# A change to a kernel

A Trainium2 kernel in raw Bass. Each change is traced through the code before it is run; then its result is given, and at the end why.

## The inputs

From the reference program:

~~~python
D_MODEL = 1024
BATCH = 1
SEQ = 512
DEPTH = 1
MIX_WIDTH = D_MODEL
POOL_WIDTH = D_MODEL // 4
POOL_WINDOWS = (2, 4, 8, 16)
POOL_GROUP = POOL_WIDTH // len(POOL_WINDOWS)
HEAD_DIM = 64
ATTN_WIDTH = MIX_WIDTH - POOL_WIDTH
N_HEADS = ATTN_WIDTH // HEAD_DIM
DILATED_CONFIGS = ((128, 1), (512, 4), (2048, 16))
BLOCK = 128
ROPE_THETA = 10000.0
IN_WIDTH = POOL_WIDTH + 3 * ATTN_WIDTH
_FF_RAW = -(-8 * D_MODEL // 3)
D_FF = ((_FF_RAW + 255) // 256) * 256
EPS = 1e-6
DEPTH_2 = 2
CHUNK = 64
N_MIXERS = 2
RET_HEADS = 4
RET_QK_DIM = 256
RET_V_DIM = 512
RET_IN = 2 * RET_HEADS * RET_QK_DIM + 2 * RET_HEADS * RET_V_DIM
SB_HEADS = 16
SB_HEAD_DIM = D_MODEL // SB_HEADS
SB_QBLOCK = 128
FFN_HIDDEN = -(-(8 * D_MODEL) // (3 * 256)) * 256
N_RET = (DEPTH_2 + 1) // 2
N_SB = DEPTH_2 // 2
_drawn_inputs = setup_inputs
def setup_inputs(seed=0):
    out = dict(first_inputs(seed))
    for name, value in second_inputs(seed + 1).items():
        if name != "x":
            out[name + "_2"] = value
    return out
def setup_inputs(seed=0):
    import zlib
    import numpy as np
    out = dict(_drawn_inputs(seed))
    spreads = {}
    factors = {'mix_norm_2': 3.348,
     'ffn_norm_2': 4.622,
     'ret_out_norm_2': 7.667,
     'sb_q_norm_2': 99.496,
     'sb_k_norm_2': 99.315}
    for name, (base, spread) in spreads.items():
        noise = np.random.default_rng([zlib.crc32(name.encode()), seed]).standard_normal(out[name].shape)
        drawn = base * np.exp(spread * noise) if base else spread * noise
        out[name] = __import__('jax').numpy.asarray(drawn.astype(out[name].dtype))
    for name, factor in factors.items():
        out[name] = (out[name] * factor).astype(out[name].dtype)
    return out
~~~

## The kernel

This version passes the check below. Parts that the changes do not touch are left out, as marked.

~~~python
from contextlib import ExitStack
import numpy as np
import concourse.bass as bass
from concourse import mybir
P = 128
T = 512
D = 1024
DC = D // P
FF = 2816
FC = FF // P
HALF = FC // 2
SEVEN = (7, 8, 8)
# ... lines 13 to 19 left out
RET_H, RET_QT, RET_VT = 4, 2, 4
PAIRS3 = 8
TB = T // P
# ... lines 23 to 27 left out
LOG_EXP = "natural_log_exp_and_others"
# ... lines 29 to 47 left out
G_RET = G_POOL + POOL_TILES
G_Q = G_RET + RET_H * RET_VT
G_K = G_Q + 1
G_EPS = G_K + 1
G_COLS = G_EPS + 1
WIDE = 1280
T_AT = [0, 512, 1024, 896]
S_AT = [896, 1024, 512, 0]
def t_width(block):
    return T - P * block
def s_width(block):
    return P * (block + 1)
class Unit:
    def __init__(self, first, i=0, step=0):
# ... lines 62 to 64 left out
        self.first = first
# ... lines 66 to 74 left out
        self.eng, self.sem, self.base, self.n, self.start = eng, sem, 0, 0, 0
    def at(self, index, per, but=0):
        self.n = 0
        self.base = index * per + (self.start - but)
    def end(self, count=None):
# ... lines 80 to 86 left out
def build(nc, ins, out_t):
    ctx = ExitStack()
    with ctx:
        def alloc(stack, name, shape, dt=F32):
            return stack.enter_context(nc.sbuf_tensor(name, shape, dt))
        def sb(name, shape, dt=F32):
            return alloc(ctx, name, shape, dt)
        def sem(name):
            return ctx.enter_context(nc.semaphore(name))
        def scratch(tensors):
            with ExitStack() as stack:
                return [alloc(stack, *t) for t in tensors]
        X = sb("X", [P, DC, T])
        HH = sb("HH", [P, DC, T], F32R)
        HL = sb("HL", [P, DC, T], F32R)
# ... lines 102 to 104 left out
        RB = sb("RB", [P, T])
        ACC = sb("ACC", [P, T])
        SQ = scratch([(f"SQ{s}", [P, T]) for s in range(2)])
        ACCH, ACCL = scratch([("ACCH", [P, T], F32R), ("ACCL", [P, T], F32R)])
        sb("SQ_SPACE", [P, 2 * T])
        GAINS = sb("GAINS", [P, G_COLS])
        RBT = sb("RBT", [P, TB])
        IDENT = sb("IDENT", [P, P])
# ... lines 113 to 115 left out
        MH, _, ML, G1, SG, U1, _, F = scratch([
            ("MH", [P, FC, T], F32R), ("PAST_MH", [P, 128]), ("ML", [P, FC, T], F32R), ("G1", [P, T]), ("SG", [P, T]),
            ("U1", [P, T]), ("HD_SPACE", [P, T]), ("F", [P, DC, T])])
        TH, _, SH7, SL7, _, HD, _, S3, TL, R = scratch([
# ... lines 120 to 122 left out
        TB22, _, SUMS7, _, _, _, TSUM = scratch([
            ("TB22", [P, 4, T // 2]), ("UP_TO_SL7", [P, 6 * T + 16 + 28 * P]), ("SUMS7", [P, 28, P]), ("UP_TO_HD", [P, 112]),
            ("HD_TILES", [P, FC * T]), ("G1_TO_S3", [P, 4 * T]), ("TSUM", [P, 16, T // 2])])
        _, RAW3, WH3, _, WL3 = scratch([("TILES_H", [P, FC - 4, T]), ("RAW3", [P, DC, P]), ("WH3", [P, DC, P], F32R),
                                        ("TILES_L", [P, (FC - 2) * T + 128]), ("WL3", [P, DC, P], F32R)])
        _, RAW7 = scratch([("TILES_M1H", [P, DC * T]), ("RAW7", [P, DC, P])])
        _, RAW5 = scratch([("UP_TO_PR", [P, 26 * T]), ("RAW5", [P, DC, P])])
        _, RAW6 = scratch([("ALL_TILES", [P, 2 * FC * T + 128]), ("RAW6", [P, HALF, P])])
# ... lines 131 to 154 left out
        M2H, M2L, CS2, SN2, DECAY, QT2, KT2, SC2, _, O2, SG2, TA, TC, SH = scratch([
# ... lines 156 to 159 left out
        _, QL, KL, SL, VL = scratch([
            ("UP_TO_QT2", [P, 35 * T]), ("QL", [P, RET_QT, T], F32R), ("KL", [P, RET_QT, T], F32R),
            ("SL", [P, WIDE], F32R), ("VL", [P, TB, T], F32R)])
        _, VH, _, QH, KH = scratch([
# ... lines 164 to 184 stand in the diff
        SUMS = {1: 1, 3: 2, 5: 3, 6: 4, 7: 5}
        MEANS = {0: 1, 2: 2, 4: 3, 5: 4, 6: 5, 7: 6}
# ... lines 187 to 190 left out
        B = [ctx.enter_context(nc.psum_tensor(f"B{n}", [P, T], F32)) for n in range(8)]
# ... lines 192 to 255 left out
        s_act = sem("scalar_steps")
        def gain(base, c):
            return GAINS[:, bass.ds(c + base, 1)]
        def wait_unit(eng, u):
            eng.wait_ge(s_unit, u.index + 1)
        def split_hi(act, u, chunks):
            if not chunks:
                return
            raw, wh, _ = place(u, chunks)
            act.wait_ge(s_raw[u.s], u.m * 16 + 16)
            if isinstance(u.m, int) and u.index in OWN:
                act.wait_ge(s_unit, OWN_FREE[u.index])
            elif not (isinstance(u.m, int) and u.index < 2):
                act.wait_ge(s_hi_used, u.index + 1 - back(u))
            if isinstance(u.m, int) and u.index == 4:
                act.wait_ge(s_lo, 3)
            act.copy(wh, raw).then_inc(s_hi, 1)
        def use_unit(pe, u, bank, chunks, xh, xl, k0=0, start=True, stop=True, before=None):
# ... lines 274 to 279 left out
        def high_part(pe, u, bank, chunks, xh, xl, k0=0, start=True, halfway=None, at=DC // 2):
            wh = WH[u.s]
            pe.wait_ge(s_hi, u.index + 1)
# ... lines 283 to 288 stand in the diff
        def low_part(pe, u, bank, chunks, xh, k0=0, stop=True):
            wl = WL[u.s]
# ... lines 291 to 295 left out
        def start_unit(pe, u, bank, chunks, xh, xl, before, k0=0, start=True):
# ... lines 297 to 307 left out
        def some_chunks(pe, u, bank, which, xh, xl, before, weights=None):
# ... lines 309 to 317 left out
        def finish_unit(pe, u, bank, chunks, xh, xl, before, k0=0, stop=True, weights=None):
# ... lines 319 to 381 left out
        r_sum_lo = sem("r_sum_lo")
        r_mean = sem("r_mean_ready")
# ... lines 384 to 391 stand in the diff
        b_sqh = sem("b_squares_hi")
        b_sql = sem("b_squares_lo")
        b_mean = sem("b_qk_mean")
        b_rq = sem("b_qk_rnorm")
        b_qk = sem("b_qk_ready")
        b_vs = sem("b_v_scaled")
# ... lines 398 to 424 stand in the diff
                if isinstance(u.m, int) and (u.index in OWN or u.index in BACK):
                    sp.wait_ge(s_raw[u.s], u.m * 16)
                if not (isinstance(u.m, int) and (u.index < 2 or u.index in OWN)):
                    sp.wait_ge(s_lo, u.index + 1 - back(u))
                sp.dma_start(place(u, chunks)[0], source).then_inc(s_raw[u.s], 16)
            at = {False: 0, True: 0}
            first = 0
            for count, chunks, large in STRETCHES:
                stream = ins["w_large" if large else "w_small"].rearrange("u p (c n) -> u p c n", c=chunks)
                start = 0
                if first == 0:
                    sp.dma_start(GAINS[:], ins["gains"]).then_inc(s_gains, 16)
# ... lines 437 to 465 left out
                if first == U_RET:
                    for n in range(2):
                        load_unit(Unit(first + n), stream[at[large] + n], chunks)
                    start = 1
                if first == U_SB:
# ... lines 471 to 477 stand in the diff
                    start = (U_LAST - U_SB) // 2 + 1
                if start < count // 2:
                    with sp.Fori(start, count // 2) as i:
# ... lines 481 to 484 left out
            for c in range(DC - 1):
                sp.wait_ge(s_taken, 8 * 5 + c + 1)
                sp.dma_start(out_t[:, c, :], X[:, c, :]).then_inc(s_out, 16)
            sp.wait_ge(s_taken, 8 * 5 + DC)
            sp.dma_start(out_t[:, DC - 1, SECOND], X[:, DC - 1, SECOND]).then_inc(s_out, 16)
            sp.wait_ge(s_out, 16 * DC + 16)
        @block.gpsimd
        def _(pool):
# ... lines 493 to 508 left out
            for count, chunks in stretches:
# ... lines 510 to 530 left out
                if first == U_SB + 2:
                    pool.wait_ge(b_sql, 1)
                    split_lo(Unit(U_SB + 2), chunks)
                    pool.wait_ge(b_qk, 2)
                    split_lo(Unit(U_SB + 3), chunks)
                    start = 1
# ... lines 537 to 543 stand in the diff
                if start < count // 2:
# ... lines 545 to 549 left out
        def _(pe):
            def mean_of_sum(n):
                if n == 0:
                    pe.wait_ge(s_sq_used, DC)
                    pe.matmul(B[7][:], MEAN[:], ACC[:], start=True, stop=True).then_inc(s_mean, 1)
# ... lines 555 to 561 left out
            def last_by_halves(n, t, units, chunks, xh, xl, banks, means):
                outs = [(B[b][:, 0:T // 2], half) for b, half in zip(banks, (FIRST, SECOND))]
                mean_first, mean_second = (B[b][:, 0:T // 2] for b in means)
                for u in units[:-1]:
                    _, wh, wl = place(u, chunks)
# ... lines 567 to 578 left out
                _, wh, wl = place(u, chunks)
# ... lines 580 to 778 left out
            def some_out(b, which):
                if 0 in which:
                    if b == 0:
                        pe.wait_ge(a_vs, PAIRS1)
                    else:
                        pe.wait_ge(a_v, PAIRS1)
                some_chunks(pe, Unit(U_OUT1 + b), B[b][:], which, M1H, M1L, ready_m1)
# ... lines 786 to 914 left out
            def head_mean(h):
                if isinstance(h, int):
                    pe.wait_ge(r_acc, h * 3 + 3)
                    pe.matmul(B[7][:], MEAN[:], ACC[:], start=True, stop=True).then_inc(r_mean, 1)
                    return
                pe.wait_ge(r_sum_lo, h + 1)
                pe.matmul(B[7][:], MEANR[:], ACCH[:], start=True, stop=False)
                pe.matmul(B[7][:], MEANR[:], ACCL[:], start=False, stop=True).then_inc(r_mean, 1)
# ... lines 923 to 1069 left out
            def some_out(b, which):
                if 0 in which:
                    if b == 0:
                        pe.wait_ge(b_v, PAIRS3)
                    else:
                        pe.wait_ge(b_rq, PAIRS3 * 2)
                some_chunks(pe, Unit(U_OUT3 + b), B[b][:], which, M3H, M3L, ready_m3)
# ... lines 1077 to 1083 stand in the diff
                    pe.matmul(B[5][:], WH4[:, c, :], M3L[:, c, :], start=False, stop=False)
            def third_lo(which):
                pe.wait_ge(s_lo, U_LAST + 1)
                for c in which:
                    pe.matmul(B[5][:], WL4[:, c, :], M3H[:, c, :], start=False, stop=False)
            def finish_out(b):
                finish_unit(pe, Unit(U_OUT3 + b), B[b][:], DC, M3H, M3L, ready_m3)
            def stick_stage(j, jp, a, ap):
                u = None if j is None else Unit(U_SB + 3 * jp, j[1], 6)
                jj = None if j is None else j[0]
                first = isinstance(jj, int) and jj == 0
# ... lines 1095 to 1145 stand in the diff
                        pe.wait_ge(b_rq, jj * 2 + 1)
                    for sb_ in range(TB):
# ... lines 1148 to 1154 stand in the diff
                    pe.wait_ge(b_vs, jj + 1)
                    for tb in range(TB):
                        mm = pe.transpose(B[0][:, P * tb:P * tb + P], V3[:, P * tb:P * tb + P], IDENT[:])
                    mm.then_inc(b_vt, 1)
# ... lines 1159 to 1184 stand in the diff
                    finish_unit(pe, Unit(U_LAST), B[5][:], DC, M3H, M3L, ready_m3, weights=(WH4, WL4))
                else:
                    if first:
                        pe.wait_ge(s_taken, 8 * 4 - 1)
                        use_unit(pe, u, B[0][:], DC, HH, HL, before=ready_h(4))
                        mean_of_sum(6)
                    else:
# ... lines 1192 to 1212 stand in the diff
                        turn_v()
                        z(Z_ORDER[4:])
# ... lines 1215 to 1226 left out
        def _(act):
            EPSC = GAINS[:, G_EPS:G_EPS + 1]
# ... lines 1229 to 1242 left out
            def input_block(f):
                g_ffn = (G_FFN1, G_FFN2, G_FFN3)[f]
                for c in range(4):
                    act.activation(TB22[:, c, :], X[:, 4 + c, SECOND], ACT.Copy,
                                   scale=gain(g_ffn, 4 + c)).then_inc(t_b22, 1)
# ... lines 1248 to 1514 left out
                def copy_v():
                    act.wait_ge(a_vt, a + 1)
                    act.copy(VN1[:, ap, :, :], B[1][:].rearrange("p (t d) -> p t d", t=TB)).then_inc(a_v, 1)
# ... lines 1518 to 1578 left out
            def ret_head(h):
# ... lines 1580 to 1582 left out
                def copy_v(tb):
                    act.activation(VH[:, tb, :], B[tb][:], ACT.Copy, scale=RBT[:, tb:tb + 1]).then_inc(r_v, 1)
# ... lines 1585 to 1637 left out
            sum_hi(5)
# ... lines 1639 to 1697 stand in the diff
                        act.wait_ge(b_sql, jj * 2 + n)
                    act.activation(SQ3[:], QS[:, n, :], ACT.Square).then_inc(b_sq, 1)
                    act.wait_ge(b_sq, jj * 2 + n + 1)
                    if not (first and n == 0):
                        act.wait_ge(b_mean, jj * 2 + n)
                    act.copy(SQH[:], SQ3[:]).then_inc(b_sqh, 1)
                def mixed_hi(a):
# ... lines 1705 to 1767 stand in the diff
                stick_stage((i * 2 + 2, i + 1), 0, i * 2 + 1, 1)
                stick_stage((i * 2 + 3, i + 1), 1, i * 2 + 2, 0)
            last_hi()
            stick_stage(None, None, PAIRS3 - 1, 1)
# ... lines 1772 to 1779 left out
        def _(dve):
# ... lines 1781 to 1866 left out
                def weights(u):
                    dve.wait_ge(s_hi, u.index + 1)
                    dve.wait_ge(s_unit, u.index - 1)
                    raw, wh, wl = place(u)
                    dve.tensor_tensor(wl, raw, wh.bitcast(F32), ALU.subtract).then_inc(s_lo, 1)
# ... lines 1872 to 2182 left out
                def scale_v():
                    wait_unit(dve, u + 2)
                    if j:
                        dve.wait_ge(a_vt, j)
                    dve.tensor_tensor(V1[:], B[0][:], RB[:], ALU.mult).then_inc(a_vs, 1)
                def mixed_lo(a):
                    dve.wait_ge(s_m_hi, PAIR_DONE[a])
                    dst = a + POOL_TILES
                    dve.tensor_tensor(M1L[:, dst, :], B[7][:], M1H[:, dst, :].bitcast(F32),
                                      ALU.subtract).then_inc(s_m, 1)
# ... lines 2193 to 2293 left out
            def ret_head(h):
# ... lines 2295 to 2326 left out
                def scale(n, bank, dst, done):
# ... lines 2328 to 2378 left out
            rnorm(6)
            def stick_stage(j, jp, a, ap):
# ... lines 2381 to 2434 stand in the diff
                def scale_qk(n):
                    wait_unit(dve, u + n)
                    if not first:
                        dve.wait_ge(b_qk, jj * 2 + n - 1)
                    dve.tensor_tensor(QS[:, n, :], B[n][:], RB[:], ALU.mult).then_inc(b_qs, 1)
                def squares_lo(n):
                    dve.wait_ge(b_sqh, jj * 2 + n + 1)
                    if not (first and n == 0):
                        dve.wait_ge(b_mean, jj * 2 + n)
                    dve.tensor_tensor(SQL[:], SQ3[:], SQH[:].bitcast(F32), ALU.subtract).then_inc(b_sql, 1)
                def norm_qk(n):
                    dve.wait_ge(b_rq, jj * 2 + n + 1)
                    dve.wait_ge(b_qs, jj * 2 + n + 1)
# ... lines 2448 to 2511 stand in the diff
                stick_stage((i * 2 + 3, i + 1), 1, i * 2 + 2, 0)
            stick_stage(None, None, PAIRS3 - 1, 1)
# ... lines 2514 to 2518 left out
def tables():
# ... lines 2520 to 2531 left out
        branches += (dist >= 0) & (dist % dilation == 0)
    out["bias"] = np.where(branches > 0, 8.0 * np.log(np.maximum(branches, 1)), -1e30)
# ... lines 2534 to 2542 stand in the diff
    return {k: np.ascontiguousarray(v, np.float32) for k, v in out.items()}
def unit_tiles(w):
    k, n = w.shape
    return w.reshape(k // P, P, n // P, P).transpose(2, 1, 0, 3)
def halves(tiles):
    n, _, k, _ = tiles.shape
    return tiles.reshape(n, P, 2, k // 2, P).transpose(0, 2, 1, 3, 4).reshape(2 * n, P, k // 2, P)
def interleaved(*parts):
    return np.stack(parts, axis=1).reshape(-1, *parts[0].shape[1:])
# ... lines 2552 to 2595 left out
def kernel(**inputs):
# ... lines 2597 to 2601 left out
    ins = {k.removeprefix("in_"): nc.dram_tensor(k, a.shape, mybir.dt.from_np(a.dtype), kind="ExternalInput").ap()
# ... lines 2603 to 2608 left out
~~~

## The check

Each version is built for the chip and then run in the instruction-level simulator with its race detector on. The run must end, and the outputs must be finite and agree with the reference within bounds. A version can fail by a data race, a semaphore race, a deadlock, NaN or inf, wrong values, a read of memory that it has not written, or a refusal by the build. The simulator fills memory that was never written with NaN and refuses most reads of bytes that still belong to an earlier tile.

## Change 1, to the kernel above

~~~diff
--- before.py
+++ after.py
@@ -164,21 +164,15 @@
             ("HEADS_0_TO_2_H", [P, 12 * T]), ("VH", [P, TB, T], F32R), ("HEADS_0_TO_2_L", [P, 12 * T]),
             ("QH", [P, RET_QT, T], F32R), ("KH", [P, RET_QT, T], F32R)])
         SQ4, = scratch([("SQ4", [P, DC, T])])
-        XH_AT = 2 * T + 2 * TB * P + 2 * T + 2 * T + T + 5 * 2 * WIDE + 3 * P
-        (M3H, M3L, QT3, KT3, VN3, QS, SQH, SQL, RQ, ZS, LG, SP, SPH, SPL, LATER, ALL, HEADMEAN, XH, XL) = scratch([
+        (M3H, M3L, QT3, KT3, VN3, QS, SQH, SQL, RQ, STAY, BETA, ONES, PT3, HEADMEAN, HEADMEAN32, RAW4, WH4, WL4, LEFT) = scratch([
             ("M3H", [P, DC, T], F32R), ("M3L", [P, DC, T], F32R), ("QT3", [P, 2, T]), ("KT3", [P, 2, T]),
             ("VN3", [P, 2, TB, P]), ("QS", [P, 2, T]), ("SQH", [P, T], F32R), ("SQL", [P, T], F32R),
-            ("RQ", [P, T]), ("ZS", [P, 2, WIDE]),
-            ("LG", [P, 2, WIDE]), ("SP", [P, 2, WIDE]), ("SPH", [P, 2, WIDE], F32R), ("SPL", [P, 2, WIDE], F32R),
-            ("LATER", [P, P], F32R), ("ALL", [P, P], F32R),
-            ("HEADMEAN", [P, P], F32R), ("XH", [P, 2, 640], F32R), ("XL", [P, 2, 640], F32R)])
-        _, WL4, _, RAW4, _, WH4, _ = scratch([
-            ("TILES_3", [P, 2 * DC, T]), ("WL4", [P, DC, P], F32R), ("UP_TO_XH", [P, XH_AT]),
-            ("RAW4", [P, DC, P]), ("PAST_RAW4", [P, 2 * P]), ("WH4", [P, DC, P], F32R), ("PAST_WH4", [P, 2 * P])])
+            ("RQ", [P, 2, T]), ("STAY", [P, 2, WIDE]), ("BETA", [P, 2, WIDE]), ("ONES", [P, WIDE]), ("PT3", [P, 2, WIDE]),
+            ("HEADMEAN", [P, P], F32R), ("HEADMEAN32", [P, P]), ("RAW4", [P, DC, P]), ("WH4", [P, DC, P], F32R),
+            ("WL4", [P, DC, P], F32R), ("LEFT", [P, 2, WIDE + 8])])
         U_LAST = U_OUT3 + 2
-        MASK, V3, SQ3 = ACC, SQ[0], SQ[1]
+        MASK, V3, SQ3 = ACC[:, 0:2 * P], SQ[0], SQ[1]
         GS, US, CW = ACC, SQ[0], SQ[1][:, 0:T // 2]
-        TRI32, HEADMEAN32 = ZS[:, 0, 0:2 * P], ZS[:, 0, 2 * P:3 * P]
         CONSTS = [(IDENT[:], "ident"), (MEAN[:], "mean"), (BIAS[:], "bias"), (CS1[:], "cos1"), (SN1[:], "sin1"),
                   (INV[:], "inv_counts"), (WPOOL[:], "w_pool")]
         N_CONST = len(CONSTS)
@@ -283,6 +277,8 @@
             for c in range(chunks):
                 if halfway is not None and c == at:
                     halfway()
+                if isinstance(at, tuple) and c in at:
+                    halfway(c)
                 pe.matmul(bank, wh[:, c, :], xh[:, k0 + c, :], start=(start and c == 0), stop=False)
                 mm = pe.matmul(bank, wh[:, c, :], xl[:, k0 + c, :], start=False, stop=False)
             mm.then_inc(s_hi_used, 1)
@@ -384,8 +380,9 @@
         r_root = sem("r_root_ready")
         r_ro = sem("r_rnorm_ready")
         r_p = sem("r_products_ready")
-        b_tab = sem("b_tables_landed")
-        b_tri = sem("b_tables_copied")
+        b_tab = sem("b_head_means_landed")
+        b_hm = sem("b_head_means_rounded")
+        b_ones = sem("b_row_ends_ready")
         b_mask = sem("b_mask_landed")
         b_qs = sem("b_qk_scaled")
         b_sq = sem("b_qk_squared")
@@ -398,27 +395,22 @@
         b_vt = sem("b_v_turned")
         b_v = sem("b_v_ready")
         b_z = sem("b_z_ready")
-        b_zs = sem("b_z_copied")
-        b_abs = sem("b_abs_ready")
-        b_ex = sem("b_exp_ready")
-        b_lg = sem("b_log_ready")
-        b_sp = sem("b_softplus_ready")
-        b_hi = sem("b_softplus_hi")
-        b_lo = sem("b_softplus_lo")
-        b_sum = sem("b_softplus_blocks_added")
-        b_xhi = sem("b_added_hi")
-        b_xlo = sem("b_added_lo")
-        b_later = sem("b_later_ready")
-        b_arg = sem("b_exponent_ready")
+        b_masked = sem("b_z_masked")
+        b_stay = sem("b_stay_ready")
+        b_beta = sem("b_beta_ready")
+        b_left = sem("b_products_ready")
         b_w = sem("b_weights_ready")
+        b_turned = sem("b_weights_turned")
+        b_pt_dve = sem("b_weights_copied_vector")
+        b_pt_act = sem("b_weights_copied_scalar")
         b_pv = sem("b_values_summed")
         TAKEN = 4
         SUM_BANKS = (0, 4, 5, 6)
-        LATER_AT = ((2, 3, (4, 0)), (5, 6, (4, 256)))
-        Z_ORDER = ((0, 0, 2, 0), (1, 0, 5, 0), (0, 2, 4, 0), (1, 1, 6, 0), (0, 1, 3, 0), (1, 2, 4, 256), (0, 3, 3, 384),
-                   (1, 3, 6, 384))
-        LATER_PIECES = (((2, 0, 0, 512), (3, 0, 512, 512), (4, 0, 1024, 256)),
-                        ((5, 0, 0, 512), (6, 0, 512, 512), (4, 256, 1024, 256)))
+        ROW_ENDS = (511, 895, 1023, 1279)
+        Z_ORDER = ((0, 3, 2, 0), (1, 3, 5, 0), (0, 1, 4, 0), (1, 2, 6, 0), (0, 2, 3, 0), (1, 1, 4, 256), (0, 0, 3, 384),
+                   (1, 0, 6, 384))
+        def z_pieces(h):
+            return ((0, B[(2, 5)[h]][:]), (1024, B[4][:, 256 * h:256 * h + 256]), (512, B[(3, 6)[h]][:]))
         @block.sync
         def _(sp):
             def load_unit(u, source, chunks):
@@ -471,7 +463,6 @@
                     with sp.Fori(start, (U_LAST - U_SB) // 2) as i:
                         for n in range(2):
                             load_unit(Unit(first + n, i, 2), stream[i * 2 + (at[large] + n)], chunks)
-                    sp.wait_ge(b_later, (2 * PAIRS3 - 2) * 3)
                     sp.wait_ge(s_raw[0], Unit(U_LAST - 2).m * 16 + 16)
                     sp.dma_start(RAW4[:], stream[at[large] + U_LAST - U_SB]).then_inc(s_raw[0], 16)
                     load_unit(Unit(U_LAST + 1), stream[at[large] + U_LAST + 1 - U_SB], chunks)
@@ -537,7 +528,7 @@
                 if first == U_LAST:
                     pool.wait_ge(s_hi, Unit(U_LAST).index + 1)
                     pool.wait_ge(b_z, 8 * PAIRS3)
-                    pool.wait_ge(b_lo, 2 * PAIRS3)
+                    pool.wait_ge(b_w, 2 * PAIRS3)
                     pool.tensor_tensor(WL4[:], RAW4[:], WH4[:].bitcast(F32), ALU.subtract).then_inc(s_lo, 1)
                     split_lo(Unit(U_LAST + 1), chunks)
                     start = 1
@@ -1077,7 +1068,7 @@
             def third_hi(which):
                 for c in which:
                     if c == 0:
-                        pe.wait_ge(b_zs, 8 * PAIRS3 - 3)
+                        pe.wait_ge(b_beta, 6 * PAIRS3 - 2)
                         pe.wait_ge(s_hi, U_LAST + 1)
                     ready_m3(c)
                     pe.matmul(B[5][:], WH4[:, c, :], M3H[:, c, :], start=(c == 0), stop=False)
@@ -1095,51 +1086,38 @@
                 first_a = isinstance(a, int) and a == 0
                 def z(order):
                     pe.wait_ge(b_qk, jj * 2 + 2)
-                    for h, sb_, bank, at in order:
-                        w = t_width(sb_)
+                    if a is not None:
+                        pe.wait_ge(b_pt_dve, a * 4 + 4)
+                        pe.wait_ge(b_pt_act, a * 2 + 2)
+                    for h, tb, bank, at in order:
+                        w = s_width(tb)
                         r = slice(64 * h, 64 * h + 64)
-                        if a is not None and (h, sb_) in ((0, 0), (1, 0), (0, 2)):
-                            pe.wait_ge(b_arg, a * 6 + {(0, 0): 1, (1, 0): 4, (0, 2): 6}[h, sb_])
                         if h == 1 and bank == 4:
                             pe.wait_ge(b_z, jj * 8 + 3)
-                        pe.matmul(B[bank][:, at:at + w], KT3[r, jp, P * sb_:P * sb_ + P], QT3[r, jp, P * sb_:T],
+                        pe.matmul(B[bank][:, at:at + w], QT3[r, jp, P * tb:P * tb + P], KT3[r, jp, 0:w],
                                   start=True, stop=True).then_inc(b_z, 1)
-                def later(h):
+                def turn(h):
                     hd = a * 2 + h
-                    pe.wait_ge(b_lo, hd + 1)
-                    pe.wait_ge(b_zs, a * 8 + 8)
-                    def add(weights, bank, o, at, w, start=False, stop=False, parts=(SPH, SPL)):
-                        for n, part in enumerate(parts):
-                            mm = pe.matmul(B[bank][:, o:o + w], weights, part[:, h, at:at + w],
-                                           start=(start and n == 0), stop=(stop and n == 1), skip_group_check=True)
-                        return mm
-                    (b0, b1, (b2, o2)) = LATER_AT[h]
+                    pe.wait_ge(b_w, hd + 1)
+                    full, rest = ((2, 3), (5, 6))[h]
                     if j is None and h == 1:
-                        b0, b1 = LATER_AT[0][:2]
-                        pe.wait_ge(b_arg, hd * 3 - 2)
-                    add(LATER[:], b0, 0, T_AT[0], 512, start=True)
-                    if j is not None:
-                        pe.wait_ge(b_xlo, hd * 2 + 1)
-                        add(ALL[:], b0, P, 0, 384, stop=True, parts=(XH, XL)).then_inc(b_later, 1)
+                        full, rest = 6, 3
+                        pe.wait_ge(b_pt_dve, a * 4 + 2)
+                        pe.wait_ge(b_pt_act, a * 2 + 1)
+                    elif h == 1:
+                        pe.wait_ge(b_pt_dve, a * 4 + 3)
                     else:
-                        add(ALL[:], b0, P, T_AT[1], 384)
-                        add(ALL[:], b0, 256, T_AT[2], 256)
-                        add(ALL[:], b0, 384, T_AT[3], P, stop=True).then_inc(b_later, 1)
-                    if j is None and h == 1:
-                        pe.wait_ge(b_arg, hd * 3 - 1)
-                    add(LATER[:], b1, 0, T_AT[1], 512, start=True)
-                    if j is not None:
-                        pe.wait_ge(b_xlo, hd * 2 + 2)
-                        add(ALL[:], b1, P, 384, 256, stop=True, parts=(XH, XL)).then_inc(b_later, 1)
-                    else:
-                        add(ALL[:], b1, P, T_AT[2], 256)
-                        add(ALL[:], b1, 256, T_AT[3], P, stop=True).then_inc(b_later, 1)
-                    if h == 1:
-                        pe.wait_ge(b_arg, hd * 3)
-                    add(LATER[:], b2, o2, T_AT[2], 256, start=True)
-                    add(ALL[:], b2, o2 + P, T_AT[3], P, stop=True).then_inc(b_later, 1)
+                        pe.wait_ge(b_beta, a * 6 + 5)
+                    for blocks in (((0, full, 0),), ((1, rest, 0), (3, rest, 384)), ((2, 4, 256 * h),)):
+                        for sb_, bank, at in blocks:
+                            for tb in range(sb_, TB):
+                                col = S_AT[tb] + P * sb_
+                                o = at + P * (tb - sb_)
+                                mm = pe.transpose(B[bank][:, o:o + P], BETA[:, h, col:col + P], IDENT[:])
+                        mm.then_inc(b_turned, 1)
                 def values():
-                    pe.wait_ge(b_w, a * 2 + 2)
+                    pe.wait_ge(b_pt_dve, a * 4 + 4)
+                    pe.wait_ge(b_pt_act, a * 2 + 2)
                     pe.wait_ge(b_v, a + 1)
                     pe.wait_ge(s_m, a + M_BASE[4])
                     if j is not None:
@@ -1148,7 +1126,7 @@
                         w = t_width(sb_)
                         for h in range(2):
                             mm = pe.matmul(B[7][64 * h:64 * h + 64, P * sb_:T], VN3[:, ap, sb_, 64 * h:64 * h + 64],
-                                           LG[:, h, T_AT[sb_]:T_AT[sb_] + w], start=(sb_ == 0),
+                                           PT3[:, h, T_AT[sb_]:T_AT[sb_] + w], start=(sb_ == 0),
                                            stop=(sb_ == TB - 1), skip_group_check=True)
                     mm.then_inc(b_pv, 1)
                 def turn_v():
@@ -1159,26 +1137,22 @@
                 def head_mean(n, bank):
                     pe.wait_ge(b_sql, jj * 2 + n + 1)
                     if first:
-                        pe.wait_ge(b_tri, 3)
+                        pe.wait_ge(b_hm, 1)
                     if a is not None:
                         pe.wait_ge(s_m, a + M_BASE[4])
                     pe.matmul(B[bank][:], HEADMEAN[:], SQH[:], start=True, stop=False)
                     pe.matmul(B[bank][:], HEADMEAN[:], SQL[:], start=False, stop=True).then_inc(b_mean, 1)
                 if j is None:
                     some_out(0, range(0, 6))
+                    turn(0)
                     some_out(1, range(0, 5))
                     some_out(0, range(6, 7))
-                    some_out(1, range(5, 6))
-                    later(0)
-                    some_out(1, range(6, 7))
+                    turn(1)
+                    some_out(1, range(5, 7))
                     third_hi(range(0, 3))
-                    later(1)
-                    third_hi(range(3, 5))
-                    third_lo(range(0, 3))
                     values()
-                    third_lo(range(3, 5))
-                    third_hi(range(5, 7))
-                    third_lo(range(5, 6))
+                    third_hi(range(3, 7))
+                    third_lo(range(0, 6))
                     finish_out(0)
                     finish_out(1)
                     third_lo(range(6, 7))
@@ -1192,21 +1166,22 @@
                         pe.wait_ge(b_v, jj)
                         use_unit(pe, u, B[0][:], DC, HH, HL)
                         pe.wait_ge(b_rq, jj * 2)
+                    if a is not None:
+                        turn(0)
                     use_unit(pe, u + 1, B[1][:], DC, HH, HL)
                     if a is None:
                         head_mean(0, 7)
                     pe.wait_ge(b_qs, jj * 2 + 1)
                     if a is not None:
-                        high_part(pe, u + 2, B[0][:], DC, HH, HL, halfway=lambda: head_mean(0, 7))
-                        later(0)
-                        head_mean(1, 1)
+                        turn(1)
+                        high_part(pe, u + 2, B[0][:], DC, HH, HL, halfway=lambda c: head_mean(*((0, 7) if c == 2 else (1, 1))),
+                                  at=(2, 6))
                     else:
                         high_part(pe, u + 2, B[0][:], DC, HH, HL, halfway=lambda: head_mean(1, 1), at=6)
                     low_part(pe, u + 2, B[0][:], DC, HH)
                     if a is not None:
-                        later(1)
+                        z(Z_ORDER)
                         turn_v()
-                        z(Z_ORDER)
                         values()
                     else:
                         z(Z_ORDER[:4])
@@ -1639,59 +1614,43 @@
             root(5)
             ffn(1, U_FFN2, HALF)
             outputs(3, 6, U_DOWN2, 2, HALF, DC, gain_next=G_MIX3)
-            act.dma_start(TRI32, ins["tri"]).then_inc(b_tab, 16)
-            act.dma_start(HEADMEAN32, ins["headmean"]).then_inc(b_tab, 16)
+            act.dma_start(HEADMEAN32[:], ins["headmean"]).then_inc(b_tab, 16)
             sum_hi(6)
             root(6)
-            act.wait_ge(b_tab, 32)
-            act.copy(LATER[:], TRI32[:, 0:P]).then_inc(b_tri, 1)
-            act.copy(ALL[:], TRI32[:, P:2 * P]).then_inc(b_tri, 1)
-            act.copy(HEADMEAN[:], HEADMEAN32).then_inc(b_tri, 1)
+            act.wait_ge(b_tab, 16)
+            act.copy(HEADMEAN[:], HEADMEAN32[:]).then_inc(b_hm, 1)
             act.wait_ge(s_rb, 7)
-            act.dma_start(MASK[:], ins["mask"]).then_inc(b_mask, 16)
+            act.dma_start(MASK, ins["mask"]).then_inc(b_mask, 16)
             def stick_stage(j, jp, a, ap):
                 u = None if j is None else Unit(U_SB + 3 * jp, j[1], 6)
                 jj = None if j is None else j[0]
                 first = isinstance(jj, int) and jj == 0
                 first_a = isinstance(a, int) and a == 0
-                def abs_term(h):
-                    act.wait_ge(b_zs, a * 8 + (4 * h + 4))
+                def stay(h):
+                    for (at, z), masked in zip(z_pieces(h), ((1, 3, 4), (2, 3, 5))[h]):
+                        act.wait_ge(b_masked, a * 5 + masked)
+                        if not first_a:
+                            act.wait_ge(b_left, a * 2 + h - 1)
+                        w = z.shape[-1]
+                        act.activation(STAY[:, h, at:at + w], z, ACT.Sigmoid, scale=-0.125).then_inc(b_stay, 1)
+                def beta(h):
                     if not first_a:
-                        act.wait_ge(b_xlo, a * 4 + (2 * h - 2))
-                    act.activation(SP[:, h, :], ZS[:, h, :], ACT.Abs).then_inc(b_abs, 1)
-                def exp_term(h):
-                    hd = a * 2 + h
-                    act.wait_ge(b_abs, hd + 1)
-                    act.activation(SP[:, h, :], SP[:, h, :], ACT.Exp, scale=-1.0 if j is not None else 1.0)\
-                       .then_inc(b_ex, 1)
-                def log_term(h):
-                    act.wait_ge(b_ex, a * 2 + h + 1)
+                        act.wait_ge(b_turned, a * 6 + 3 * h - 3)
+                    for at, z in z_pieces(h):
+                        w = z.shape[-1]
+                        act.activation(BETA[:, h, at:at + w], z, ACT.Sigmoid, scale=0.125).then_inc(b_beta, 1)
+                def copy_turned():
+                    hd = a * 2 + 1
                     if not first_a:
                         act.wait_ge(b_pv, a)
-                    act.activation(LG[:, h, :], SP[:, h, :], ACT.Ln, bias=1.0).then_inc(b_lg, 1)
-                def softplus_hi(h):
-                    hd = a * 2 + h
-                    act.wait_ge(b_sp, hd + 1)
-                    if not first_a:
-                        act.wait_ge(b_later, hd * 3 - 3)
-                    act.copy(SPH[:, h, :], SP[:, h, :]).then_inc(b_hi, 1)
-                def added_hi(h):
-                    hd = a * 2 + h
-                    act.wait_ge(b_sum, hd * 2 + 2)
-                    if not first_a:
-                        act.wait_ge(b_later, hd * 3 - 3)
-                    act.copy(XH[:, h, 0:384], SP[:, h, 512:896]).then_inc(b_xhi, 1)
-                    act.copy(XH[:, h, 384:640], SP[:, h, 1024:1280]).then_inc(b_xhi, 1)
-                def weights(h):
-                    hd = a * 2 + h
-                    if j is None:
-                        for n, (_, _, at, w) in enumerate(LATER_PIECES[h]):
-                            act.wait_ge(b_arg, hd * 3 + n + 1)
-                            ins_ = act.activation(LG[:, h, at:at + w], LG[:, h, at:at + w], ACT.Exp)
-                        ins_.then_inc(b_w, 1)
-                        return
-                    act.wait_ge(b_arg, hd * 3 + 3)
-                    act.activation(LG[:, h, :], LG[:, h, :], ACT.Exp).then_inc(b_w, 1)
+                    act.wait_ge(b_turned, hd * 3 + 1)
+                    act.copy(PT3[:, 1, 0:512], B[5][:]).then_inc(b_pt_act, 1)
+                    act.wait_ge(b_turned, hd * 3 + 3)
+                    act.copy(PT3[:, 1, 1024:1280], B[4][:, 256:512]).then_inc(b_pt_act, 1)
+                def last_turned(h):
+                    act.wait_ge(b_pv, a)
+                    act.wait_ge(b_turned, (a * 2 + h) * 3 + 3)
+                    act.copy(PT3[:, h, 1024:1280], B[4][:, 256 * h:256 * h + 256]).then_inc(b_pt_act, 1)
                 def squares(n):
                     act.wait_ge(b_qs, jj * 2 + n + 1)
                     if not (first and n == 0):
@@ -1705,63 +1664,43 @@
                     act.wait_ge(b_pv, a + 1)
                     act.copy(M3H[:, a, :], B[7][:]).then_inc(s_m_hi, 1)
                 def copy_v():
-                    act.wait_ge(b_vt, jj + 1)
-                    act.copy(VN3[:, jp, :, :], B[0][:].rearrange("p (t d) -> p t d", t=TB)).then_inc(b_v, 1)
+                    act.wait_ge(b_vt, a + 1)
+                    act.copy(VN3[:, ap, :, :], B[0][:].rearrange("p (t d) -> p t d", t=TB)).then_inc(b_v, 1)
                 if a is not None:
-                    if j is not None:
-                        abs_term(0)
+                    act.preload_act_table(ACT.Sigmoid)
+                    stay(0)
+                    beta(0)
+                    copy_v()
+                    stay(1)
                     if not first_a:
                         mixed_hi(a - 1)
-                    exp_term(0)
-                    log_term(0)
+                    beta(1)
                 if j is not None:
                     split_hi(act, u + 2, DC)
-                if a is not None:
-                    if j is not None:
-                        abs_term(1)
-                        softplus_hi(0)
-                        exp_term(1)
-                        squares(0)
-                        log_term(1)
-                        added_hi(0)
-                    else:
-                        exp_term(1)
-                        softplus_hi(0)
-                        log_term(1)
-                    softplus_hi(1)
+                    if a is not None:
+                        act.preload_act_table_set(LOG_EXP)
+                    squares(0)
+                    split_hi(act, u + 3, DC)
+                    squares(1)
+                    if a is not None:
+                        copy_turned()
+                    rn(0, jj, first)
+                    rn(1, jj, first)
+                    split_hi(act, u + 4, DC)
                 else:
-                    squares(0)
-                if j is not None:
-                    squares(1)
-                    rn(0, jj, first)
-                    if a is not None:
-                        added_hi(1)
-                        rn(1, jj, first)
-                        weights(0)
-                        split_hi(act, u + 3, DC)
-                        copy_v()
-                        weights(1)
-                        split_hi(act, u + 4, DC)
-                    else:
-                        rn(1, jj, first)
-                        split_hi(act, u + 3, DC)
-                        split_hi(act, u + 4, DC)
-                        copy_v()
-                else:
-                    weights(0)
-                    weights(1)
+                    last_turned(0)
+                    last_turned(1)
                     mixed_hi(a)
             def last_hi():
                 act.wait_ge(s_raw[0], Unit(U_LAST).m * 16 + 16)
-                act.wait_ge(b_later, (2 * PAIRS3 - 2) * 3)
                 act.copy(WH4[:], RAW4[:]).then_inc(s_hi, 1)
             def rn(n, jj, first):
                 act.wait_ge(b_mean, jj * 2 + n + 1)
-                if not (first and n == 0):
-                    act.wait_ge(b_qk, jj * 2 + n)
-                act.activation(RQ[:], B[(7, 1)[n]][:], ACT.Ln, bias=EPSC).then_inc(s_act, 1)
+                if not first:
+                    act.wait_ge(b_qk, jj * 2 + n - 1)
+                act.activation(RQ[:, n, :], B[(7, 1)[n]][:], ACT.Ln, bias=EPSC).then_inc(s_act, 1)
                 act.wait_ge(s_act, jj * 2 + n + 1)
-                act.activation(RQ[:], RQ[:], ACT.Exp, scale=-0.5).then_inc(b_rq, 1)
+                act.activation(RQ[:, n, :], RQ[:, n, :], ACT.Exp, scale=-0.5).then_inc(b_rq, 1)
             stick_stage((0, 0), 0, None, None)
             stick_stage((1, 0), 1, 0, 0)
             with act.Fori(0, PAIRS3 // 2 - 1) as i:
@@ -2381,54 +2320,31 @@
                 u = None if j is None else Unit(U_SB + 3 * jp, j[1], 6)
                 jj = None if j is None else j[0]
                 first = isinstance(jj, int) and jj == 0
-                def take_z(h):
-                    full, rest = ((2, 3), (5, 6))[h]
-                    for n, (sb_, bank, at) in enumerate(((0, full, 0), (1, rest, 0), (3, rest, 384), (2, 4, 256 * h))):
-                        w = t_width(sb_)
-                        if h == 0 and n < 2:
-                            dve.wait_ge(b_z, a * 8 + (8 if n else 1))
-                        dve.scalar_tensor_tensor(out=ZS[:, h, T_AT[sb_]:T_AT[sb_] + w], in0=B[bank][:, at:at + w],
-                                                 scalar=0.125, in1=MASK[:, 0:w], op0=ALU.mult,
-                                                 op1=ALU.add).then_inc(b_zs, 1)
-                def negabs(h):
-                    dve.wait_ge(b_zs, a * 8 + (4 * h + 4))
+                def mask_z():
+                    both = MASK.rearrange("p (h n) -> p h n", h=2)
+                    for n, z, mask in ((1, B[2][:, 384:512], MASK[:, 0:P]), (2, B[5][:, 384:512], MASK[:, 0:P]),
+                                       (6, B[4][:].rearrange("p (h n) -> p h n", h=2)[:, :, P:2 * P], both),
+                                       (7, B[3][:, 256:512], MASK), (8, B[6][:, 256:512], MASK)):
+                        dve.wait_ge(b_z, a * 8 + n)
+                        dve.tensor_tensor(z, z, mask, ALU.add).then_inc(b_masked, 1)
+                def products(h):
+                    dve.wait_ge(b_stay, a * 6 + (3 * h + 3))
+                    dve.tensor_tensor_scan(LEFT[:, h, WIDE - 1::-1], STAY[:, h, ::-1], ONES[:, ::-1], 1.0, ALU.mult,
+                                           ALU.max).then_inc(b_left, 1)
+                def weights(h):
+                    hd = a * 2 + h
+                    dve.wait_ge(b_beta, a * 6 + (3 * h + 3))
+                    dve.wait_ge(b_left, hd + 1)
+                    dve.tensor_tensor(BETA[:, h, :], BETA[:, h, :], LEFT[:, h, 1:WIDE + 1], ALU.mult).then_inc(b_w, 1)
+                def copy_turned(h, pieces):
                     if not (isinstance(a, int) and a == 0):
-                        dve.wait_ge(b_xlo, a * 4 + (2 * h - 2))
-                    dve.scalar_tensor_tensor(out=SP[:, h, :], in0=ZS[:, h, :], scalar=-1.0, in1=ZS[:, h, :],
-                                             op0=ALU.mult, op1=ALU.min).then_inc(b_abs, 1)
-                def softplus(h):
-                    hd = a * 2 + h
-                    dve.wait_ge(b_lg, hd + 1)
-                    dve.scalar_tensor_tensor(out=SP[:, h, :], in0=ZS[:, h, :], scalar=0.0, in1=LG[:, h, :],
-                                             op0=ALU.max, op1=ALU.add).then_inc(b_sp, 1)
-                def softplus_lo(h):
-                    hd = a * 2 + h
-                    dve.wait_ge(b_hi, hd + 1)
-                    dve.tensor_tensor(SPL[:, h, :], SP[:, h, :], SPH[:, h, :].bitcast(F32),
-                                      ALU.subtract).then_inc(b_lo, 1)
-                def add_blocks(h):
-                    hd = a * 2 + h
-                    dve.wait_ge(b_lo, hd + 1)
-                    dve.tensor_tensor(SP[:, h, 1152:1280], SP[:, h, 1152:1280], SP[:, h, 896:1024],
-                                      ALU.add).then_inc(b_sum, 1)
-                    dve.wait_ge(b_sum, hd * 2 + 1)
-                    dve.tensor_tensor(SP[:, h, 640:896], SP[:, h, 640:896], SP[:, h, 1024:1280],
-                                      ALU.add).then_inc(b_sum, 1)
-                def added_lo(h):
-                    hd = a * 2 + h
-                    for n, (to, at, w) in enumerate(((0, 512, 384), (384, 1024, 256))):
-                        dve.wait_ge(b_xhi, hd * 2 + n + 1)
-                        dve.tensor_tensor(XL[:, h, to:to + w], SP[:, h, at:at + w],
-                                          XH[:, h, to:to + w].bitcast(F32), ALU.subtract).then_inc(b_xlo, 1)
-                def exponent(h, pieces):
-                    hd = a * 2 + h
+                        dve.wait_ge(b_pv, a)
                     for n in pieces:
-                        bank, o, at, w = LATER_PIECES[h][n]
-                        if j is None and n < 2:
-                            bank = LATER_PIECES[0][n][0]
-                        dve.wait_ge(b_later, hd * 3 + n + 1)
-                        dve.tensor_tensor(LG[:, h, at:at + w], ZS[:, h, at:at + w], B[bank][:, o:o + w],
-                                          ALU.subtract).then_inc(b_arg, 1)
+                        at, bank, o, w = ((0, (2, 5)[h], 0, 512), (512, (3, 6)[h], 0, 512), (1024, 4, 256 * h, 256))[n]
+                        if j is None and h == 1:
+                            bank = (6, 3)[n]
+                        dve.wait_ge(b_turned, a * 6 + (3 * h + n + 1))
+                        dve.tensor_copy(PT3[:, h, at:at + w], B[bank][:, o:o + w]).then_inc(b_pt_dve, 1)
                 def mixed_lo(a):
                     dve.wait_ge(s_m_hi, a + (M_BASE[4] + 1))
                     dve.tensor_tensor(M3L[:, a, :], B[7][:], M3H[:, a, :].bitcast(F32), ALU.subtract).then_inc(s_m, 1)
@@ -2448,64 +2364,52 @@
                     if not (isinstance(jj, int) and jj < 2):
                         dve.wait_ge(b_z, jj * 8 - 8)
                     dve.scalar_tensor_tensor(out=(QT3, KT3)[n][:, jp, :], in0=QS[:, n, :],
-                                             scalar=GAINS[:, G_Q + n:G_Q + n + 1], in1=RQ[:], op0=ALU.mult,
+                                             scalar=GAINS[:, G_Q + n:G_Q + n + 1], in1=RQ[:, n, :], op0=ALU.mult,
                                              op1=ALU.mult).then_inc(b_qk, 1)
+                def scale_v():
+                    wait_unit(dve, u + 2)
+                    if not first:
+                        dve.wait_ge(b_vt, jj)
+                    dve.tensor_tensor(V3[:], B[0][:], RB[:], ALU.mult).then_inc(b_vs, 1)
                 if a is None:
                     for n in range(2):
                         scale_qk(n)
                         squares_lo(n)
                     norm_qk(0)
-                elif j is not None:
-                    take_z(0)
-                    take_z(1)
-                    if not (isinstance(a, int) and a == 0):
-                        mixed_lo(a - 1)
-                    softplus(0)
-                    scale_qk(0)
-                    softplus_lo(0)
-                    add_blocks(0)
-                    squares_lo(0)
-                    softplus(1)
-                    scale_qk(1)
-                    added_lo(0)
-                    softplus_lo(1)
-                    if isinstance(a, int) and a == 0:
-                        squares_lo(1)
-                        add_blocks(1)
-                    else:
-                        add_blocks(1)
-                        squares_lo(1)
-                    norm_qk(0)
-                    added_lo(1)
-                else:
-                    take_z(0)
-                    take_z(1)
-                    negabs(0)
-                    negabs(1)
+                    norm_qk(1)
+                    scale_v()
+                    return
+                mask_z()
+                products(0)
+                weights(0)
+                products(1)
+                if not (isinstance(a, int) and a == 0):
                     mixed_lo(a - 1)
-                    softplus(0)
-                    softplus_lo(0)
-                    softplus(1)
-                    exponent(0, range(1))
-                    softplus_lo(1)
-                    exponent(0, range(1, 2))
-                if a is not None:
-                    exponent(0, range(3) if j is not None else range(2, 3))
-                if j is not None and a is None:
-                    norm_qk(1)
-                if j is not None:
-                    wait_unit(dve, u + 2)
-                    if not first:
-                        dve.wait_ge(b_vt, jj)
-                    dve.tensor_tensor(V3[:], B[0][:], RB[:], ALU.mult).then_inc(b_vs, 1)
-                if j is not None and a is not None:
-                    norm_qk(1)
-                if a is not None:
-                    exponent(1, range(3))
-                    if j is None:
-                        mixed_lo(a)
+                if j is None:
+                    weights(1)
+                    copy_turned(0, range(2))
+                    copy_turned(1, range(2))
+                    mixed_lo(a)
+                    return
+                scale_qk(0)
+                weights(1)
+                copy_turned(0, range(3))
+                squares_lo(0)
+                scale_qk(1)
+                copy_turned(1, range(1, 2))
+                squares_lo(1)
+                norm_qk(0)
+                norm_qk(1)
+                scale_v()
+            for h in range(2):
+                dve.memset(LEFT[:, h, WIDE:WIDE + 8], 1.0).then_inc(b_ones, 1)
+            dve.memset(ONES[:], 0.0).then_inc(b_ones, 1)
+            dve.wait_ge(b_ones, 3)
+            for end in ROW_ENDS:
+                dve.memset(ONES[:, end:end + 1], 1.0).then_inc(b_ones, 1)
             stick_stage((0, 0), 0, None, None)
             dve.wait_ge(b_mask, 16)
+            dve.wait_ge(b_ones, 3 + len(ROW_ENDS))
             stick_stage((1, 0), 1, 0, 0)
             with dve.Fori(0, PAIRS3 // 2 - 1) as i:
                 stick_stage((i * 2 + 2, i + 1), 0, i * 2 + 1, 1)
@@ -2534,9 +2438,8 @@
     gamma = 1.0 - 2.0 ** (-5.0 - np.arange(RET_H))
     seen = (t // 64) >= (p // 64)
     out["decay"] = np.stack([np.where(seen, g ** np.abs(t - p) / 16.0, 0.0) for g in gamma])
-    out["mask"] = np.where(t > p, 0.0, -1e30)
+    out["mask"] = np.tile(np.where(np.arange(P)[None, :] < p, 0.0, -1e30), (1, 2))
     q = np.arange(P)[None, :]
-    out["tri"] = np.concatenate([(p >= q).astype(float), np.ones((P, P))], axis=1)
     out["headmean"] = np.where(p // 64 == q // 64, 1.0 / 64, 0.0)
     windows = np.array([[2, 8], [4, 16]])
     out["inv_counts"] = np.stack([1.0 / np.minimum(t + 1, windows[p // 64, n]) for n in range(POOL_TILES)], axis=1)
~~~

### Trace

1. The diff, hunk by hunk.
 - Scratch: ZS, LG, SP, SPH, SPL, LATER, ALL, XH, XL go; STAY, BETA, ONES, PT3, LEFT, HEADMEAN32 come; RQ gains two slots; RAW4/WH4/WL4 get their own room; MASK becomes `ACC[:, 0:2 * P]`.
 - `high_part`: tuple `at`, with `halfway(c)`.
 - Semaphores: b_masked, b_stay, b_beta, b_left, b_turned, b_pt_dve, b_pt_act, b_hm, b_ones. Z_ORDER is now by query block.
 - sync and gpsimd: the b_later wait goes; b_lo becomes b_w.
 - pe: z transposed, `turn`, `values`, a new order.
 - act: sigmoids, copies, RQ slots. dve: mask, scan, product, copies.
 - Tables: mask retiled, tri dropped.

2. Space. In words per partition: M3H and M3L 8192, QT3/KT3 2048, VN3 1024, QS 1024, SQH/SQL 1024, RQ 1024, STAY 2560, BETA 2560, ONES 1280, PT3 2560, HEADMEAN pair 256, RAW4/WH4/WL4 3072, LEFT 2576. The sum is 29200 words, 57.03 T. The MH stack alone is 2·22·T + 128 + 4T + 8T = 56T + 128 = 28800 words; the retention stack holds HEADS_0_TO_2 and more, at least 35T + 2T + 2T + 2.5T + 4T = 45.5T. The old stick stack: 8192+2048+1024+1024+1024+512+12800+384+2560 = 29568 words. The new one is smaller, so space closes.

3. Aliasing. HEADMEAN32 lies at 8192+2048+1024+1024+1024+1024+2560+2560+1280+2560+128 = 23424 words, 45.75T. The DMA is issued by act after `outputs(3, ...)`, before `sum_hi(6)`. Is that room still read by down-projection work? In the MH layout MH ends at 22T, ML runs 22.25T to 44.25T, then G1 44.25T, SG 45.25T to 46.25T, U1, HD_SPACE, F from 48.25T. So HEADMEAN32 sits in SG (if that layout serves ffn 1). SG is used in the FFN, whose gates are finished before `outputs`; act's own waits for the last MH pieces are unprinted. The old HEADMEAN32 in ZS at 8192+2048+1024+1024+1024+512 = 13824 words, 27T, was in ML, read by the last down matmuls. SG is read earlier than ML, so the new place is no tighter on that count. HEADMEAN at 23296, 45.5T, is also SG.
 LEFT and ONES are memset by dve before its first stage, after `rnorm(6)`. LEFT starts at 26624 words, 52T, inside F chunks 3.5 to 8; ONES at 19456 to 20736 is ML. rnorm(6) needs the mean of sum 6, which follows all output squares, hence every down matmul. F's use ends with X's additions. Closed, with F's readers unprinted.

4. RAW4/WH4/WL4 at 45.99... words 23552 to 26624: no longer alias, so dropping the b_later waits in sync and in `last_hi` is consistent. RAW4 is written once, late; WH4 waits for s_raw.

5. Z layout. S_AT = [896,1024,512,0], widths 128,256,384,512. Order by h=0: tb3 bank2 w512; tb1 bank4 at0 w256; tb2 bank3 at0 w384; tb0 bank3 at384 w128. h=1: bank5, bank6 tb2, bank4 at256, bank6 at384. z_pieces: bank2 -> 0, bank4 -> 1024, bank3 -> 512: tb2 at 512..896, tb0 at 896..1024. Matches S_AT.
 Diagonals: tb3 block columns 384:512, tb1 128:256, tb2 256:384 with tb0 384:512. Masks for 256:512 repeat twice. Right. b_z order indices: 1=(0,3), 2=(1,3), 3=(0,1), 4=(1,2), 5=(0,2), 6=(1,1), 7=(0,0), 8=(1,0). The masks wait 1, 2, 6, 7, 8. Good. The mask keeps keys q<p, strictly lower, matching t>p before.

6. Bank conflicts in mask_z. Bank 4: h=1 matmul waits b_z jj*8+3, the same engine's earlier matmul; mask waits 6. Bank 3 mask waits 7, both matmuls done. Stay h=0 reads bank 2 after masked 1, bank 4 after masked 3, bank 3 after masked 4. h=1: bank 5 at 2, bank 4 at 3, bank 6 at 5. DVE on bank 5 against ACT on bank 2: different. Next DVE write of bank 4 is before masked 3. Closed.

7. Scan. Can the row ends seed correctly? LEFT[n] = max(STAY[n]*LEFT[n+1], ONES[n]), running downwards from 1279. Op0 multiplies data0 by the state, op1 max with data1. At a row end ONES=1, so LEFT[end]=max(stay*prev,1)=1, and the row end's own stay is masked to sigmoid(1e30·0.125)=1. Is the end column masked in every row? The last key column of diagonal block is q=127, p≤127: q<p false always, so masked. LEFT[end]=1 right. Ends: tb3 ends 511, tb2 895, tb0 1023, tb1 1279. Matches ROW_ENDS. Weight at n is BETA[n]*LEFT[n+1]: for n=end, beta=0. For n=end−1, LEFT[end]=1. For others, the product of stays over later keys. LEFT[1280]=1 is memset. The index slices: `LEFT[:, h, WIDE - 1::-1]` gives 1279..0, 1280 elements; `STAY[:, h, ::-1]` likewise; LEFT slot has 1288 columns. Max with zeros keeps nonnegatives. Correct. The scale -0.125 gives 1−sigmoid; masked −1e30·−0.125 saturates to 1, no inf. The mask is added before the scale: finite.

8. Stay overwritten hazards: `act.wait_ge(b_left, a*2+h-1)`: for h=0 of a needs products(0) of a−1, count 2(a−1)+1=2a−1. Right. LEFT overwrite by products against weights of a−1: same engine DVE, with a stage between and `b_left`/`b_w` chain; weights(h) of a−1 completes before turn(h), b_turned and copies awaited by DVE before. Closed. weights waits b_left hd+1.
 BETA overwrite: b_turned a*6+3h−3: for h=0 6(a−1)+3. Right.

9. turn. BETA [128 queries, 128 keys] transposed gives [keys, queries] at bank offset at+P(tb−sb). For sb 0, bank full, offsets 0..511; sb 1 rest 0..383; sb 3 rest 384; sb 2 bank 4, two blocks. PT3 layout T_AT=[0,512,1024,896]: pieces 0->0, rest->512 with sb 3 at 896, 4->1024. Right. Transpose fp32 into fp32 PSUM with IDENT fp32, legal as turn_v does. PE writes to banks 2,3,4 for turn(0) wait only b_w hd+1. b_w(0) requires beta(0) all three, so ACT has finished banks 2, 4 and 3 for h=0. But bank 4 right half is read by ACT stay(1)/beta(1) while turn(0) writes bank 4 left.

10. That is guarded: before the sb 2 block? The line `pe.wait_ge(b_beta, a * 6 + 5)` stands in the `else` for h==0, reached when not h==1. b_beta order: h=1 pieces are bank 5 (4), bank 4 (5), bank 6 (6). So 5 means bank 4 is done by beta(1), and stay(1) precedes on the same queue. DVE masking was earlier. Closed. Deadlock? beta(1) and what precedes it on ACT wait b_turned(a−1), masked, b_left of a−1, b_vt a+1, and mixed_hi(a−1). Fine.

11. turn(1), middle: banks 5, 6, 4. b_w hd+1 implies beta(1) done. `b_pt_dve a*4+3` covers DVE's three head 0 copies, bank 4 included. DVE per stage: copy_turned(0, range 3)=3, copy_turned(1, 1)=1, total 4. ACT: bank 5 and bank 4, two. Then ACT reads bank 4 after b_turned hd*3+3 while DVE is past it. Right. Values wait 4a+4 and 2a+2. Last stage: DVE (0: 2) + (1: 2) = 4; ACT last_turned 2; good. In the last stage turn(1) waits b_pt_dve a*4+2, ACT a*2+1, banks 6, 3, 4. b_turned group order is full, rest, bank 4. `bank=(6,3)[n]`. Good. Bank 5 is third_hi's, waiting b_beta 6*8−2=46: h=1's bank 5 piece of a=7 is 42+4=46. Right. Banks 0 and 1: some_out(0) waits b_v, some_out(1) b_rq.

12. b_v and V. copy_v now sits in `a` with b_vt a+1: stage jj scales and turns, next stage copies. In the last stage copy_v is for a=7; some_out(0) waits b_v 8. PE: `pe.wait_ge(b_v, jj)` before bank 0, met by copy_v in the same ACT stage, after stay(0), beta(0), which need z of a, masked, and b_left and b_turned of a−1. Fine. VN3 slot ap overwrite: values(a−2) is done, as mixed_hi(a−2) waited b_pv. turn_v: waits b_vs. In the printed order z then turn_v then values; values(a) needs b_v a+1, met.
 DVE V3: waits b_vt jj. Good.

13. Order in the middle stage. PE: unit 0, (waits b_rq), turn(0), unit 1, b_qs wait, turn(1), high_part with head_mean. PE turn(0) needs weights(0): DVE mask, products, weights(0), products(1), mixed_lo(a−1). mixed_lo needs mixed_hi(a−1), after ACT's stay(1), itself before beta(1). DVE scale_qk(0) precedes weights(1), needs unit 0: PE passed. copy_turned(0) waits for turn(0), which needs b_beta 5. scale_qk(1) needs unit 1 on PE, after turn(0): its s_hi comes from an ACT split_hi, whose place precedes or follows? Unit u uses split_hi from the prior stage; ACT's splits here are u+2, u+3, u+4, as before, so u+1 came prior. Split_hi(u+2) follows beta(1); split_hi(u+3) precedes squares(1) and waits s_hi_used for u+3−back. With a three-slot ring that is unit u's or u+1's use, already issued. If it were a two-slot ring, u+3 would free after u+1's use, before high_part(u+2). turn(1) on PE waits b_pt_dve 3 and b_w: DVE passes. head_mean(0) in high_part needs b_sql 1; squares_lo(0) after copy_turned(0). head_mean(1) writes bank 1: needs b_sql 2, squares after scale_qk(1) read bank 1. ACT squares(1) requires `b_sql jj*2+1`. copy_turned in DVE range(1,2) waits turn(1) third... index a*6+3+2, issued on PE before high_part. ACT split_hi(u+4) comes after rn(1): needs u+4−back used, fine.

14. head_mean bank 7 waits s_m for a: `s_m ≥ a + M_BASE`, mixed_lo(a−1). Good. squares(1) waits b_mean jj*2+1? PE head_mean(0) at c==2, before c==6. ACT: squares(1)'s copy waits b_mean(0): fine. SQH overwritten by squares(0): waits b_mean jj*2. Good. RQ slot n: waits b_qk jj*2+n−1, for n of jj−1. Right; slot 1's norm is count 2jj. jj*2+1−1=2jj. Right. QS: scale_qk waits same; good.

15. z(jj) writes banks 2..6 after b_pt_dve and b_pt_act of a, b_qk 2jj+2. All readers of the banks done. For a None: z(order[:4]), turn_v, z(rest); b_z h==1 bank 4 waits jj*8+3. Fine. KT3/QT3 overwrite by norm waits b_z jj*8−8; fine. In the a=None stage the first z's have banks 2..6 from earlier phases; use_unit u there waits `s_taken, 8*4-1`. Banks used before: z(order[:4]) now writes 2,5,4,6, as before.

16. MASK written by DMA to ACC after s_rb 7, waited b_mask. mask_z runs only from stage (1,...). `ins["mask"]` is now [P, 256]; matches. `MASK.rearrange` on an AP is used; `act.dma_start(MASK, ...)` passes an AP. mask_z's first, ONES slice `ONES[:, ::-1]` in the scan. A negative step for a DVE operand: the Trainium skill's perf mode conditions name step ±1, so the chip's patterns take it. In place z in PSUM: one PSUM input, mask in SBUF, legal fp32 write.

17. ACT tables: `preload_act_table(ACT.Sigmoid)` at stage start, then Copy. Then Square and Ln, Exp in LOG_EXP set. split_hi copy is filler in every set. Whether the preload method exists is not printed; LOG_EXP and a set preload are of the old code's vocabulary.

18. gpsimd: `b_w ≥ 2*PAIRS3` for WL4: 16 reached at the last stage by weights(1). PE's third_lo waits s_lo after turn(1), no cycle. b_left waits on b_ones: weights' LEFT[1280] covered by dve.wait b_ones 7.
 A loop semaphore check: b_sq and others keep their order. Does PE's values(a) write bank 7 after rn(0) read it? values waits s_m a+base, b_pt, b_v and, where j is not None, b_rq jj*2+1; z waited b_qk 2jj+2, implying rn done. Last stage: no rn. Closed. The last stage's ACT mixed_hi(a−1) and mixed_hi(a) exist; DVE mixed_lo both. Good. In the last stage, DVE mixed_lo(a−1) precedes weights(1) and needs mixed_hi(a−1), which waits b_pv(a). Good.

19. Weighing: every count met its producer. The riskiest access is PE's transpose into bank 4 beside ACT's head 1 reads; `pe.wait_ge(b_beta, a * 6 + 5)` closes it. Next are reversed scan operands and the early HEADMEAN32 DMA over SG, whose guards are partly unprinted. The forecast is a pass.

Verdict before the run: it passes the check (chance of passing: 77 in 100).

### Result

The version passed the check. It also gave the right result on a Trainium2 chip.

## Why change 1 passed

A near version failed with a data race:

~~~text
PsumBankConflict: PSUM bank conflict (core 0): PE WRITE(B4) and the earlier Activation READ(B4) both use PSUM bank 4, partitions 0-31, and nothing orders them: the earlier instruction is Activation instruction #881 and engine PE is only synchronized with Activation instructions through #876.
Prior Instruction I-8468 : ACT Activation out=[dt.float32@BETA_set+2304:[[2560, 128], [1, 256]]] in=[dt.float32@B4_set+256:[[512, 128], [1, 256]], 0, 0.125, 0] func=ActivationFunctionType.Sigmoid  update:S[b_beta_ready]++1
[cut]
~~~

From that version to this one:

~~~diff
--- before.py
+++ after.py
@@ -1104,4 +1104,9 @@
                         full, rest = 6, 3
                         pe.wait_ge(b_pt_dve, a * 4 + 2)
+                        pe.wait_ge(b_pt_act, a * 2 + 1)
+                    elif h == 1:
+                        pe.wait_ge(b_pt_dve, a * 4 + 3)
+                    else:
+                        pe.wait_ge(b_beta, a * 6 + 5)
                     for blocks in (((0, full, 0),), ((1, rest, 0), (3, rest, 384)), ((2, 4, 256 * h),)):
                         for sb_, bank, at in blocks:
~~~

The easiest place to break is bank 4, which both heads share. `turn(0)` puts head 0's turned block into columns 0 to 255 while Activation still reads head 1's scores from columns 256 to 511 in `stay(1)` and `beta(1)`. `pe.wait_ge(b_w, hd + 1)` covers head 0 only. For head 0 the new branch adds `pe.wait_ge(b_beta, a * 6 + 5)`. Head 1's pieces run bank 5, bank 4, bank 6, so their counts are a*6+4, +5 and +6. Count +5 is the last bank 4 score read, and `stay(1)` is earlier on the same queue.

The near version lacks this line. Its message shows a Sigmoid with scale 0.125 reading `B4_set+256` and writing `BETA_set+2304`. That offset is 1280 + 1024, `beta(1)`'s second piece. PE was ordered only through #876, and the read is #881. The PE writer is not named, but the code leaves only the transposes of `turn(0)`: `turn(1)` waits for head 1's `b_w`, and the next `z` waits for `b_pt_dve`, both of which follow `beta(1)`. The PSUM page gives the rule: engines must be kept apart by bank and quadrant, even at disjoint columns.

The same edit adds `b_pt_dve, a * 4 + 3` and, in the last stage, `b_pt_act, a * 2 + 1`. They keep `turn(1)` off bank 4 while head 0 is copied out. Removing either one alone is not run.

The trace in hindsight. The forecast was right, and step 10 decided it: `b_beta` count 5 is the bank 4 read.

False steps:
- Step 1, "RQ gains two slots": `RQ` goes from `[P, T]` to `[P, 2, T]`, so it gains one slot and has two.
- Step 3, "F chunks 3.5 to 8": `LEFT` starts at 52T and F at 48.25T, so it starts at chunk 3.75.
- Step 3, old HEADMEAN32 "at ... 13824 words, 27T": that is the start of `ZS`; HEADMEAN32 began at 14080, 27.5T.
- Step 4, "45.99": 23552 / 512 is 46.
- Step 9, "wait only b_w hd+1": `turn(0)` also waits for `b_beta`; step 10 corrects it.
- Step 13, "turn(1) third": count a*6+5 is its second group.

Step 3's F and SG readers, step 13's ring size and step 17's preload rested on unprinted lines. The pass settles them for this run, as it does the reversed scan operands.

To carry over. When a change makes one head's PE output reuse a PSUM bank that still holds another head's input, find the last read of the whole bank by every other engine. Then check that PE waits for that read's count, or for a count that implies it, even where the columns are disjoint.
